# A change to a kernel

A Trainium2 kernel in Tile. Each change is traced through the code before it is run; then its result is given, and at the end why.

## The inputs

From the reference program:

~~~python
D_MODEL = 1024
BATCH = 1
SEQ = 512
DEPTH = 1
D_MIX = D_MODEL
HEAD_DIM = 64
N_Q_HEADS = 8
N_KV_HEADS = 2
Q_PER_KV = N_Q_HEADS // N_KV_HEADS
D_ATTN = N_Q_HEADS * HEAD_DIM
D_CONV = D_MIX - D_ATTN
CONV_WIDTH = 31
WINDOW = 128
BLOCK = 128
N_BUCKETS = 32
MAX_EXACT = N_BUCKETS // 2
MAX_DISTANCE = 128
D_FF = int(math.ceil(8 * D_MODEL / 3 / 256) * 256)
EPS = 1e-6
D_Q = N_Q_HEADS * HEAD_DIM
D_KV = N_KV_HEADS * HEAD_DIM
D_IN = D_Q + 2 * D_KV + 2 * D_CONV
A_GROUPS = 4
A_GROUP_DIM = 128
A_WIDTH = A_GROUPS * A_GROUP_DIM
CHUNK = 128
N_HEADS = 4
HEAD_DIM_2 = 128
B_WIDTH = N_HEADS * HEAD_DIM_2
KV_LATENT = 256
ROT_DIM = HEAD_DIM_2 // 4
IDX_HEADS = 4
IDX_DIM = 64
IDX_ROT = IDX_DIM // 4
TOPK_MAX = 256
Q_BLOCK = 128
ROPE_THETA = 500000.0
N_BRANCHES = 2
PEER_HEADS = 8
PEER_KEY_DIM = 256
PEER_HALF = PEER_KEY_DIM // 2
N_KEYS = 128
N_EXPERTS = N_KEYS * N_KEYS
PEER_TOPK = 16
PEER_BLOCK = 128
IN_WIDTH = sum(SPLITS)
_drawn_inputs = setup_inputs
def setup_inputs(seed=0):
    out = dict(first_inputs(seed))
    for name, value in second_inputs(seed + 1).items():
        if name != "x":
            out[name + "_2"] = value
    return out
def setup_inputs(seed=0):
    import zlib
    import numpy as np
    out = dict(_drawn_inputs(seed))
    spreads = {}
    factors = {'conv_ln_b': 3.159,
     'attn_sinks': 7.174,
     'norm1_g_2': 5.615,
     'v_norm_g_2': 25.198,
     'v_norm_b_2': 24.584,
     'spatial_b_2': 2.785,
     'kv_norm_g_2': 8.0,
     'q_norm_g_2': 8.0,
     'k_norm_g_2': 8.0,
     'norm2_g_2': 56.396}
    for name, (base, spread) in spreads.items():
        noise = np.random.default_rng([zlib.crc32(name.encode()), seed]).standard_normal(out[name].shape)
        drawn = base * np.exp(spread * noise) if base else spread * noise
        out[name] = __import__('jax').numpy.asarray(drawn.astype(out[name].dtype))
    for name, factor in factors.items():
        out[name] = (out[name] * factor).astype(out[name].dtype)
    return out
~~~

## The kernel

This version passes the check below. Parts that the changes do not touch are left out, as marked.

~~~python
import math
from contextlib import ExitStack
import numpy as np
import concourse.bass as bass
import concourse.tile as tile
from concourse import mybir
from concourse._compat import with_exitstack
F32 = mybir.dt.float32
F32R = mybir.dt.float32r
F16 = mybir.dt.float16
I32 = mybir.dt.int32
U32 = mybir.dt.uint32
AF = mybir.ActivationFunctionType
OP = mybir.AluOpType
AX = mybir.AxisListType
PSUM = bass.MemoryType.PSUM
DRAM = bass.MemoryType.DRAM
EPS = 1e-6
NEG = -1.0e30
GBUFS = 3
R_US = 3.0
TOP_US = 4.0
# ... lines 23 to 36 stand in the diff
    c2 = math.floor((2 * math.pi - c1) * 2.0 ** 19) / 2.0 ** 19
    return c1, c2, float(np.float32(2 * math.pi - c1 - c2))
TWO_PI = _two_pi()
PI_LO = float(np.nextafter(np.float32(math.pi), np.float32(0)))
@with_exitstack
def tile_layers(ctx: ExitStack, tc: tile.TileContext, A: dict, out: bass.AP):
    nc = tc.nc
    V, S, T, G = nc.vector, nc.scalar, nc.tensor, nc.gpsimd
    def pool(name, bufs=1, stack=ctx, **kw):
        return stack.enter_context(tc.tile_pool(name=name, bufs=bufs, **kw))
    consts = pool("consts")
    keep = pool("keep")
    ring = pool("ring")
    small = pool("small", bufs=4)
    ps = pool("ps", bufs=4, space=PSUM)
    def bank(tag):
        return ps.tile([128, 512], F32, tag=tag, name="bank_" + tag)
# ... lines 54 to 57 left out
    ident = cst[:, C_ID:C_ID + 128]
# ... lines 59 to 62 left out
    oneD = consts.tile([128, 128], F32)
    G.memset(oneD, 1.0 / 512)
    gvec = A["gvec"]
    def bcast_row(pl, src, off, n, name):
        t = pl.tile([128, n], F32, name=name)
        nc.scalar.dma_start(t, bass.AP(tensor=src.tensor, offset=src.offset + off, ap=[[0, 128], [1, n]]))
# ... lines 69 to 91 left out
    pace = [None]
    lead = [None]
    normed = [None]
    turned = [None]
# ... lines 96 to 109 left out
    def next_unit(n=1024, after=(None, None)):
        u = unit(wt[wpos[0]], n, after)
        wpos[0] += 1
        return u
    def split(hi, lo, src):
        a = S.copy(hi, src).ins
        return a, V.tensor_tensor(lo, src, hi.bitcast(F32), op=OP.subtract).ins
    def mm3(o, lh, ll, rh, rl, start, stop):
        T.matmul(o, lh, rh, start=start, stop=False)
        T.matmul(o, lh, rl, start=False, stop=False)
        T.matmul(o, ll, rh, start=False, stop=stop)
    def rsqrt(ssq, scale, shape, after=None):
# ... lines 122 to 126 left out
    def norm(wk, src, g_b, xs=None, after=(None, None)):
# ... lines 128 to 133 left out
        normed[0] = V.scalar_tensor_tensor(xs, src, r, g_b, op0=OP.mult, op1=OP.mult).ins
        return xs
    def to_T(xs, hi, lo, tb):
        for hf in range(2):
            pt = bank("b")
            for k in range(4):
                T.transpose(pt[:, k * 128:(k + 1) * 128], xs[:, (hf * 4 + k) * 128:(hf * 4 + k + 1) * 128], ident)
            turned[0] = split(hi[:, tb, hf * 4:hf * 4 + 4, :], lo[:, tb, hf * 4:hf * 4 + 4, :],
                              pt.rearrange("p (k t) -> p k t", k=4))
    def proj_T(u, xhi, xlo, nk=8, c0=0, o=None):
        o = bank("a") if o is None else o
        for k in range(nk):
            mm3(o, u[0][:, c0 + k * 128:c0 + (k + 1) * 128], u[1][:, c0 + k * 128:c0 + (k + 1) * 128],
                xhi[:, :, k, :], xlo[:, :, k, :], k == 0, k == nk - 1)
        return o
    def proj_tok(os, chi, clo, tbs, ntot, start_k, us, kper, ncol):
        for j, u in enumerate(us):
            for tb in tbs:
                for kk in range(kper):
                    k = start_k + j * kper + kk
                    if k >= ntot:
# ... lines 155 to 164 stand in the diff
                for k in range(8):
                    mm3(res[i][:, hf * 256:(hf + 1) * 256], us[i][0][:, k * 128:(k + 1) * 128], us[i][1][:, k * 128:(k + 1) * 128],
                        xhi[:, 2 * hf:2 * hf + 2, k, :], xlo[:, 2 * hf:2 * hf + 2, k, :], k == 0, k == 7)
            yield 0.0
    def chain(*gs):
        for g_ in gs:
            yield from g_
    def zipped(*gs):
        gs = list(gs)
        while gs:
            for g_ in list(gs):
                t = next(g_, None)
                if t is None:
                    gs.remove(g_)
                else:
                    yield t
    def advance(gen, us):
        while us > 0:
            c = next(gen, None)
            if c is None:
                return 0.0
            if c == 0.0:
                return 0.0
            us -= c
        return us
    def transition(wk, src, nk, gp, gn, xhi, xlo, first, after=None, pre=None):
# ... lines 191 to 201 left out
        for tb in range(4):
# ... lines 203 to 210 left out
        last = None
        for tb in range(4):
# ... lines 213 to 215 left out
            if gp is not None:
# ... lines 217 to 221 left out
                for hf, o in enumerate((os0[tb], os1[tb])):
                    sl = slice(hf * 512, hf * 512 + 512)
                    V.scalar_tensor_tensor(xs[:, sl], o, r, g_post[:, sl], op0=OP.mult, op1=OP.mult)
                V.tensor_tensor(h[tb], h[tb], xs, op=OP.add)
                last = norm(wk, h[tb], g_next, xs)
            else:
                V.tensor_tensor(h[tb][:, 512:], h[tb][:, 512:], os1[tb], op=OP.add)
                last = norm(wk, h[tb], g_next, after(tb))
        next(first)
        to_T(last, xhi, xlo, 3)
        for _ in first:
            pass
    stc = ExitStack()
    pc = pool("cat", stack=stc, side="right")
    cathi = pc.tile([128, 4, 8, 128], F32R, name="cathi")
    catlo = pc.tile([128, 4, 8, 128], F32R, name="catlo")
    stx = ExitStack()
    px1 = pool("x1", stack=stx)
    xhi = px1.tile([128, 4, 8, 128], F32R, name="xhi")
    xlo = px1.tile([128, 4, 8, 128], F32R, name="xlo")
    with ExitStack() as st:
        wk = pool("b1n", stack=st, side="right")
        g_b = bcast_row(wk, gvec, 0, 1024, "g_pre")
# ... lines 245 to 251 stand in the diff
                next(first)
                for t2 in (2, 3):
                    nc.sync.dma_start(h[t2], A["x"][0, t2 * 128:(t2 + 1) * 128, :])
        for _ in first:
            pass
    with ExitStack() as st:
        pa = pool("b1a", stack=st)
        wk = pool("b1wk", stack=st)
        cw = pa.tile([128, 4, 34], F32, name="cw")
        nc.gpsimd.dma_start(cw, A["convp"])
        with tc.issue_after(pace[0]):
            V.tensor_scalar(cw[:, :, 0:31], cw[:, :, 0:31], 0.5, None, op0=OP.mult)
        acc = [pa.tile([128, 512], F32, name=f"acc{c}") for c in range(4)]
        def conv(c, a_ps, g_ps):
            sg = wk.tile([128, 512], F32, name="sg", bufs=2)
            S.activation(sg, g_ps, AF.Tanh, scale=0.5)
            hc = wk.tile([128, 542], F32, name="hc", bufs=3)
            V.memset(hc[:, :30], 0.0)
            V.scalar_tensor_tensor(hc[:, 30:], sg, 1.0, a_ps, op0=OP.add, op1=OP.mult)
            ac = acc[c]
            npe = N_PE_TAPS[c]
            if npe:
                cp = bank("b")
                last = pace[0]
                for j in range(npe):
                    dg = wk.tile([128, 128], F32, name="dg", bufs=3)
# ... lines 278 to 296 stand in the diff
        nc.gpsimd.dma_start(cst1, A["cst1"])
        sink = pa.tile([128, 8], F32, name="sink")
        nc.gpsimd.dma_start(sink, bass.AP(tensor=A["attn_sinks"].tensor, offset=A["attn_sinks"].offset, ap=[[0, 128], [1, 8]]))
        rb = pt_.tile([32, 8], F32, name="rb")
# ... lines 301 to 303 left out
        bps = bank("b")
        T.matmul(bps[:8, :383], rb, oh, start=True, stop=True)
        bsb = pt_.tile([8, 383], F32, name="bsb")
        S.copy(bsb, bps[:8, :383])
        dpool = pool("b1d", stack=st, space=DRAM)
        bdr = dpool.tile([8, 383], F32, name="bdr")
        nc.gpsimd.dma_start(bdr, bsb)
        bias = pa.tile([128, 8, 256], F32, name="bias")
# ... lines 312 to 314 left out
        for j in range(4):
            rev = pt_.tile([128, 2, 256], F32, name="rev", bufs=2)
            nc.gpsimd.dma_start(rev, bass.AP(tensor=bap.tensor, offset=bap.offset + 2 * j * 383, ap=[[1, 128], [383, 2], [1, 256]]))
# ... lines 318 to 322 left out
        at = pool("b1at", stack=st, side="right")
# ... lines 324 to 327 left out
        for dst in [qT[:, c, :] for c in range(4)] + [kT, vT]:
# ... lines 329 to 335 left out
        def att1(b):
            k0 = 0 if b else 128
            sas = [at.tile([128, 4, 256], F32, name="sa", bufs=SA_BUFS) for _ in range(2)]
            for cp in range(2):
                sp = [bank("b").rearrange("p (c k) -> p c k", c=2) for _ in range(2)]
                for c in range(2):
                    for n in range(2):
                        T.matmul(sp[n][:, c, k0:], qT[n * 64:(n + 1) * 64, 2 * cp + c, b * 128:(b + 1) * 128],
                                 kT[n * 64:(n + 1) * 64, (b - 1) * 128 + k0:(b + 1) * 128], start=True, stop=True)
                for n in range(2):
                    h0 = n * 4 + cp * 2
                    V.scalar_tensor_tensor(sas[n][:, 2 * cp:2 * cp + 2, k0:], sp[n][:, :, k0:], 0.125, bias[:, h0:h0 + 2, k0:],
                                           op0=OP.mult, op1=OP.add)
                yield 1.3
            op_ = bank("a")
            for n in range(2):
                sa, sk = sas[n], sink[:, n * 4:n * 4 + 4]
                m = small.tile([128, 4], F32, name="m")
                V.tensor_reduce(m, sa[:, :, k0:], axis=AX.X, op=OP.max)
# ... lines 355 to 358 left out
                V.tensor_tensor(es, sk, m, op=OP.subtract)
                S.activation(es, es, AF.Exp)
                den = small.tile([128, 4], F32, name="den")
                for c in range(4):
                    S.activation(sa[:, c, k0:], sa[:, c, k0:], AF.Exp, bias=nm[:, c:c + 1], accum_out=den[:, c:c + 1])
                yield 1.5
                V.tensor_tensor(den, den, es, op=OP.add)
                V.reciprocal(den, den)
                for c in range(4):
                    S.mul(sa[:, c, k0:], sa[:, c, k0:], den[:, c:c + 1])
                yield 1.0
                kbs = [0, 1] if b else [1]
                for kb in kbs:
                    pt = bank("b")
                    for c in range(4):
                        T.transpose(pt[:, c * 128:(c + 1) * 128], sa[:, c, kb * 128:(kb + 1) * 128], ident)
                    pT = at.tile([128, 512], F32, name="pT", bufs=2)
                    S.copy(pT, pt)
                    T.matmul(op_[n * 64:(n + 1) * 64, :], vt[:, b - 1 + kb, n * 64:(n + 1) * 64], pT,
                             start=(kb == kbs[0]), stop=(kb == 1))
                yield 0.5
            split(cathi[:, b, 0:4, :], catlo[:, b, 0:4, :], op_.rearrange("p (c t) -> p c t", c=4))
            yield 0.7
        av = chain(zipped(att1(0), att1(1)), zipped(att1(2), att1(3)))
        da = 0.0
        c23 = []
        for c in (2, 3):
            oa = proj_T(next_unit(), xhi, xlo)
            d = advance(cv, d + CONV_US)
            da = advance(av, da + ATT_US)
            og = proj_T(next_unit(), xhi, xlo)
            c23.append(conv(c, oa, og))
            d = advance(cv, d + CONV_US)
            da = advance(av, da + ATT_US)
        cv = chain(cv, zipped(*c23))
        while True:
            n1 = next(cv, None)
            da = advance(av, da + ATT2_US)
            if n1 is None:
                break
        for _ in av:
            pass
        mu = bank("b")
        for c in range(4):
            T.matmul(mu, oneD, acc[c], start=(c == 0), stop=(c == 3))
        src1 = (lambda tb, k: cathi[:, tb, k, :]), (lambda tb, k: catlo[:, tb, k, :])
        os0 = [bank("a") for _ in range(4)]
        proj_tok(os0, *src1, range(4), 8, 0, [next_unit()], 2, 512)
        var = bank("b")
        for c in range(4):
            V.tensor_tensor(acc[c], acc[c], mu, op=OP.subtract)
            sq = wk.tile([128, 512], F32, name="sg", bufs=2)
            S.activation(sq, acc[c], AF.Square)
            for tb in range(4):
                T.matmul(var[:, c * 4 + tb:c * 4 + tb + 1], sq[:, tb * 128:(tb + 1) * 128], oneD[:, 0:1], start=True, stop=True)
        v4 = small.tile([128, 4], F32, name="v4")
        V.tensor_reduce(v4, var[:, 0:16].rearrange("p (c b) -> p b c", c=4), axis=AX.X, op=OP.add)
        r4 = rsqrt(v4, 1.0, [128, 4])
        S.activation(small.tile([128, 1], F32, name="warm"), r4[:, 0:1], AF.Silu)
        rdg = wk.tile([128, 4, 128], F32, name="rdg")
        for tb in range(4):
            V.tensor_scalar(rdg[:, tb, :], ident, r4[:, tb:tb + 1], None, op0=OP.mult)
        rs = bank("b")
        T.matmul(rs, ones, rdg.rearrange("p b t -> p (b t)"), start=True, stop=True)
        proj_tok(os0, *src1, range(4), 8, 2, [next_unit()], 2, 512)
        for c in range(4):
            V.tensor_tensor(acc[c], acc[c], rs, op=OP.mult)
            sl = wk.tile([128, 512], F32, name="sg", bufs=2)
            S.activation(sl, acc[c], AF.Silu, bias=cw[:, c, 33:34], scale=cw[:, c, 32:33])
            split(xhi[:, :, c, :], xlo[:, :, c, :], sl.rearrange("p (b t) -> p b t", b=4))
        for mm in range(2):
            u = next_unit()
            for m2 in range(2):
                o = proj_T(u, xhi, xlo, nk=4, c0=m2 * 512, o=bank("b"))
                split(cathi[:, :, 4 + mm * 2 + m2, :], catlo[:, :, 4 + mm * 2 + m2, :], o.rearrange("p (b t) -> p b t", b=4))
    stx.close()
    stx = ExitStack()
    px2 = pool("x2", stack=stx)
    xhi = px2.tile([128, 4, 8, 128], F32R, name="xhi")
    xlo = px2.tile([128, 4, 8, 128], F32R, name="xlo")
    with ExitStack() as st:
        wk = pool("tr1", stack=st)
        pr = []
        transition(wk, src1, 8, 1, 2, xhi, xlo, proj_first(xhi, xlo, pr), pre=(os0, 2))
    stc.close()
    stc = ExitStack()
    pc = pool("hid", stack=stc, side="right")
    hdhi = pc.tile([128, 22, 512], F32R, name="hdhi")
    hdlo = pc.tile([128, 22, 512], F32R, name="hdlo")
    with ExitStack() as st:
        wk = pool("ffs", stack=st)
        for f in range(22):
            if f < 2:
                pg, pu = pr[2 * f], pr[2 * f + 1]
            else:
                pg = proj_T(next_unit(), xhi, xlo)
                pu = proj_T(next_unit(), xhi, xlo)
            sg = wk.tile([128, 512], F32, name="sg", bufs=2)
            S.activation(sg, pg, AF.Silu)
            V.tensor_tensor(sg, sg, pu, op=OP.mult)
            split(hdhi[:, f, :], hdlo[:, f, :], sg)
            if f == 8:
                rope_tables()
    stx.close()
    stx = ExitStack()
    px3 = pool("x3", stack=stx)
    xhi = px3.tile([128, 4, 8, 128], F32R, name="xhi")
    xlo = px3.tile([128, 4, 8, 128], F32R, name="xlo")
    chi = lambda tb, k: xhi[:, tb, k, :]
    clo = lambda tb, k: xlo[:, tb, k, :]
    ios = []
    def index_proj():
        us = [next_unit(870 if j < 2 else 580) for j in range(3)]
        for tb in range(4):
            ios.append(bank("a"))
            proj_tok(ios, chi, clo, [tb], 8, 0, us, 3, 290)
            if tb == 2:
                yield
        yield
    with ExitStack() as st:
        wk = pool("tr2", stack=st)
        transition(wk, (lambda tb, k: hdhi[:, k, tb * 128:(tb + 1) * 128],
                        lambda tb, k: hdlo[:, k, tb * 128:(tb + 1) * 128]), 22, 3, 4, xhi, xlo, index_proj())
    stc.close()
    stb = ExitStack()
    b2 = pool("b2", stack=stb)
    yahi = b2.tile([128, 4, 4, 128], F32R, name="yahi")
    yalo = b2.tile([128, 4, 4, 128], F32R, name="yalo")
    qT2 = b2.tile([128, 4, 512], F32, name="qT2")
    kT2 = b2.tile([128, 512], F32, name="kT2")
    vv = b2.tile([128, 4, 128], F32, name="vv")
    masks = [cst[:, C_CAUS:C_CAUS + 128]] + [b2.tile([128, (b + 1) * 128], F32, name=f"mask{b}") for b in range(1, 4)]
    gts = b2.tile([128, 2 * N_GATE, 512], F32, name="gts")
    sti = ExitStack()
    pi = pool("b2i", stack=sti, side="right")
    stw = ExitStack()
    wk = pool("b2w", stack=stw, side="right")
# ... lines 496 to 511 left out
    def index_block(tb):
# ... lines 513 to 517 left out
        pt = bank("b")
# ... lines 519 to 526 left out
        for h2 in range(2):
# ... lines 528 to 531 left out
            for hh in range(2):
                rl = wk.tile([128, 512], F32, name="rl", bufs=2)
                S.activation(rl[:, :n], lp[hh][:, :n], AF.Relu, scale=0.125)
                k = 2 * h2 + hh
                if k == 0:
                    V.tensor_scalar(sc, rl[:, :n], wi[:, b, 0:1], 0.0, op0=OP.mult, op1=OP.add)
                else:
                    V.scalar_tensor_tensor(sc, rl[:, :n], wi[:, b, k:k + 1], sc, op0=OP.mult, op1=OP.add)
        G.affine_select(out=sc[:, b * 128:], in_=sc[:, b * 128:], pattern=[[-1, 128]], compare_op=OP.is_ge,
                        fill=-3.0e38, base=0, channel_multiplier=1)
    for tb in range(4):
        S.copy(idx[tb][:, 0:290], ios[tb][:, :290])
    us = [next_unit(870 if j < 2 else 580) for j in range(3)]
    for tb in range(4):
        os = {tb: bank("a")}
        proj_tok(os, chi, clo, [tb], 8, 0, us, 3, 290)
        S.copy(idx[tb][:, 290:580], os[tb][:, :290])
        index_block(tb)
    def topk(b):
        sc = masks[b]
        for r_ in range(16):
            m8 = small.tile([128, 8], F32, name="m8")
            V.max(out=m8, in_=sc)
            V.match_replace(out=sc, in_to_replace=m8, in_values=sc, imm_value=-3.3e38)
# ... lines 556 to 562 stand in the diff
    ukv = next_unit(512)
    for tb in range(4):
        ckv = idx[tb][:, 0:256]
        cn = wk.tile([128, 256], F32, name="cn")
        s1 = small.tile([128, 1], F32, name="ssq1")
        S.activation(cn, ckv, AF.Square, accum_out=s1)
        r = rsqrt(s1, 1.0 / 256, [128, 1])
        V.scalar_tensor_tensor(cn, ckv, r, kvg, op0=OP.mult, op1=OP.mult)
        pt = bank("b")
# ... lines 572 to 577 stand in the diff
        d = advance(tk, d + TOPK_US)
    for tb in range(4):
        kv = bank("b")
        for k in range(2):
            mm3(kv[:, :256], cnhi[:, tb, k], cnlo[:, tb, k], ukv[0][:, k * 256:(k + 1) * 256],
                ukv[1][:, k * 256:(k + 1) * 256], k == 0, k == 1)
        S.copy(vv[:, tb, :], kv[:, 128:256])
        qk = wk.tile([128, 5, 128], F32, name="qk", bufs=2)
        s5 = small.tile([128, 5], F32, name="s5")
        for hh in range(4):
            S.activation(qk[:, hh, :], qb[tb][:, hh * 128:(hh + 1) * 128], AF.Square, accum_out=s5[:, hh:hh + 1])
        S.activation(qk[:, 4, :], kv[:, :128], AF.Square, accum_out=s5[:, 4:5])
        r = rsqrt(s5, 1.0 / 128, [128, 5])
        for hh in range(4):
            V.scalar_tensor_tensor(qk[:, hh, :], qb[tb][:, hh * 128:(hh + 1) * 128], r[:, hh:hh + 1], qkg[:, 0:128],
# ... lines 593 to 598 stand in the diff
        S.copy(qT2[:, :, tb * 128:(tb + 1) * 128], pt.rearrange("p (a t) -> p a t", a=4))
        pt = bank("b")
        T.transpose(pt[:, :128], qk[:, 4, :], ident)
        S.copy(kT2[:, tb * 128:(tb + 1) * 128], pt[:, :128])
    stw.close()
    sti.close()
    stp = ExitStack()
# ... lines 606 to 611 stand in the diff
        for hh in range(4):
            sp = bank("b")
            T.matmul(sp[:, :n], qT2[:, hh, b * 128:n], kT2[:, :n], start=True, stop=True)
            V.scalar_tensor_tensor(sa[:, hh, :n], sp[:, :n], 128.0 ** -0.5, masks[b], op0=OP.mult, op1=OP.add)
        yield 2.0
        nm = small.tile([128, 4], F32, name="nm4")
        V.tensor_reduce(nm, sa[:, :, :n], axis=AX.X, op=OP.max)
        V.tensor_scalar(nm, nm, -1.0, None, op0=OP.mult)
        den = small.tile([128, 4], F32, name="den4")
        for hh in range(4):
            S.activation(sa[:, hh, :n], sa[:, hh, :n], AF.Exp, bias=nm[:, hh:hh + 1], accum_out=den[:, hh:hh + 1])
        yield 2.0
        V.reciprocal(den, den)
        for hh in range(4):
            V.tensor_scalar(sa[:, hh, :n], sa[:, hh, :n], den[:, hh:hh + 1], None, op0=OP.mult)
        yield 1.0
        ob = bank("b")
        for kb in range(b + 1):
            pt = bank("b")
            for hh in range(4):
                T.transpose(pt[:, hh * 128:(hh + 1) * 128], sa[:, hh, kb * 128:(kb + 1) * 128], ident)
            pT = wa.tile([128, 512], F32, name="pT", bufs=2)
            S.copy(pT, pt)
            T.matmul(ob, vv[:, kb, :], pT, start=(kb == 0), stop=(kb == b))
        split(ybhi[:, b], yblo[:, b], ob.rearrange("p (a t) -> p a t", a=4))
        yield 1.0
    stw = ExitStack()
    wk = pool("b2g", stack=stw)
# ... lines 640 to 648 left out
    vbk = [bank("a") for _ in range(4)]
    for j in range(4):
        proj_tok(vbk, chi, clo, range(4), 8, 2 * j, [next_unit()], 2, 512)
        d = advance(tk, d + TOPK_US)
    vn = []
    for tb in range(4):
        gv = wk.tile([128, 512], F32, name=f"gv{tb}")
        S.activation(gv, vbk[tb], AF.Gelu_apprx_tanh)
        bst = small.tile([128, 6], F32, name="bst")
        V.bn_stats(bst, gv)
        mv = small.tile([128, 2], F32, name="mv")
        V.bn_aggr(mv, bst)
        r = rsqrt(mv[:, 1:2], 1.0, [128, 1])
        V.tensor_scalar(gv, gv, mv[:, 0:1], r, op0=OP.subtract, op1=OP.mult)
# ... lines 663 to 694 stand in the diff
    with ExitStack() as st:
        wk = pool("b2m", stack=st)
        mgr = [wk.tile([128, 512], F32, name=f"mg{m}") for m in range(8)]
        for m in range(8):
            if m < N_GATE:
                t1, t2 = gts[:, 2 * m, :], gts[:, 2 * m + 1, :]
            else:
                t1, t2 = [wk.tile([128, 512], F32, name=f"gx{j}", bufs=2) for j in range(2)]
                gate(t1)
                gate(t2)
            u = next_unit()
            pa_ = proj_T(u, yahi, yalo, nk=4, o=bank("b"))
            pb_ = proj_T(u, ybhi, yblo, nk=4, c0=512, o=bank("b"))
            V.scalar_tensor_tensor(t1, t1, 1.0, pa_, op0=OP.add, op1=OP.mult)
            V.scalar_tensor_tensor(t2, t2, 1.0, pb_, op0=OP.add, op1=OP.mult)
            V.tensor_tensor(mgr[m], t1, t2, op=OP.add)
        for m in range(8):
            x3 = mgr[m].rearrange("p (b t) -> p b t", b=4)
            S.activation(xhi[:, :, m, :], x3, AF.Copy, scale=0.5)
            V.scalar_tensor_tensor(xlo[:, :, m, :], x3, 0.5, xhi[:, :, m, :].bitcast(F32), op0=OP.mult, op1=OP.subtract)
    stb.close()
    stp.close()
    mghi, mglo = xhi, xlo
    px = pool("px", side="right")
    xhi = px.tile([128, 4, 8, 128], F32R, name="xhi")
    xlo = px.tile([128, 4, 8, 128], F32R, name="xlo")
    hn3 = h[0]
    gidx = px.tile([128, 128], I32, name="gidx")
# ... lines 723 to 732 stand in the diff
            nc.scalar.dma_start(h_dram[tb], h[tb])
        return hn3 if tb == 3 else None
    pr4 = []
    with ExitStack() as st:
        wk = pool("tr3", stack=st)
        transition(wk, (lambda tb, k: mghi[:, tb, k, :], lambda tb, k: mglo[:, tb, k, :]), 8, None, 5, xhi, xlo,
                   proj_first(xhi, xlo, pr4), xs4)
    stx.close()
    def u_block(i1, ap, tag):
        u = unit(A["ut"][i1])
        o = bank(tag)[:, :384]
        for k in range(8):
            mm3(o, u[0][:, k * 128:(k + 1) * 128], u[1][:, k * 128:(k + 1) * 128],
                xhi[:, 0:3, k, :], xlo[:, 0:3, k, :], k == 0, k == 7)
        S.activation(ap, o, AF.Gelu_apprx_tanh)
    def gather(table, k):
        r = pg.tile([128, 1024], F32, name="rows", bufs=GBUFS)
        G.indirect_dma_start(out=r, out_offset=None, in_=table,
                             in_offset=bass.IndirectOffsetOnAxis(ap=gidx[:, k:k + 1], axis=0))
        return r
    def gathered():
        for k in range(128):
            r = gather(A["peer_u"], k)
            with tc.issue_after(pace[0]):
                V.scalar_tensor_tensor(r, r, 1.0, hn3, op0=OP.mult, op1=OP.mult, accum_out=ga[:, k:k + 1])
            yield 1.2
        S.activation(ga, ga, AF.Gelu_apprx_tanh)
        V.tensor_tensor(ga, ga, ggate, op=OP.mult)
        for k in range(128):
            r = gather(A["peer_v"], k)
            with tc.issue_after(pace[0]):
                V.scalar_tensor_tensor(h[3], r, ga[:, k:k + 1], h[3], op0=OP.mult, op1=OP.add)
# ... lines 765 to 776 left out
    def routing(pr, tb):
# ... lines 778 to 783 left out
        for hh in range(0, 8, 4):
# ... lines 785 to 805 left out
        pt = bank("b")
# ... lines 807 to 819 left out
        sl = pr.tile([128, 2, 128], F32, name="slot")
# ... lines 821 to 824 left out
        V.tensor_reduce(gsu, ge, axis=AX.X, op=OP.add)
# ... lines 826 to 842 left out
        yield 2.0
        for ts in range(8):
            gt = pr.tile([128, 128, 16], F32, name="gt", bufs=2)
            for t8 in range(0, 16, 8):
                def of(j):
                    t = ts * 16 + t8
                    return sT[:, j, t:t + 8].rearrange("p (g q) -> p g q", g=2)[:, :, None, :].to_broadcast([128, 2, 128, 4])
                oh1 = pr.tile([128, 2, 128, 4], F16, name="oh1", bufs=2)
                oh2 = pr.tile([128, 2, 128, 4], F16, name="oh2", bufs=1)
                ohh = pr.tile([128, 2, 128, 4], F16, name="ohh", bufs=2)
                ohl = pr.tile([128, 2, 128, 4], F16, name="ohl", bufs=2)
# ... lines 854 to 858 left out
                for q in range(2):
                    gp = bank("b").rearrange("p (t i) -> p t i", t=4)
                    for j in range(4):
                        T.matmul(gp[:, j, :], ohh[:, q, :, j], oh1[:, q, :, j], start=True, stop=False)
# ... lines 863 to 871 stand in the diff
        ptop = pool("ptop", stack=st)
        tops = [(ptop.tile([128, 16, 16], F32, name=f"sv{tb}"), ptop.tile([128, 16, 16], U32, name=f"si{tb}")) for tb in range(4)]
        iota16 = ptop.tile([128, 128, 4], F16, name="iota16")
        V.tensor_copy(iota16, cst[:, C_IOTA:C_IOTA + 128][:, :, None].to_broadcast([128, 128, 4]))
# ... lines 876 to 878 left out
        V.tensor_copy(ident16, ident)
        st2 = ExitStack()
        pk = pool("pk", stack=st2)
# ... lines 882 to 885 left out
        def routed():
            while todo or not keyed:
                if todo:
                    yield from todo.pop(0)
# ... lines 890 to 895 stand in the diff
        keyed = []
        route = routed()
        d1 = d2 = 0.0
        for c4 in range(4):
            sb_ = [bank("b") for _ in range(4)]
            for j in range(4):
                hp = c4 * 4 + j
                qc = pk.tile([128, 512], F32, name="qc", bufs=2)
                S.copy(qc, pr4[j] if c4 == 0 else proj_T(next_unit(), xhi, xlo))
                for tb in range(4):
                    T.matmul(sb_[tb][:, j * 128:(j + 1) * 128], qc[:, tb * 128:(tb + 1) * 128], skT[:, hp, :],
                             start=True, stop=True)
                if c4:
                    d1 = advance(route, d1 + TOP_US)
            for tb in range(4):
                S.copy(sub[tb][:, c4 * 4:c4 * 4 + 4, :], sb_[tb].rearrange("p (a n) -> p a n", a=4))
            todo += [top_keys(sub[tb], tb, range(c4 * 4, c4 * 4 + 4)) for tb in (3, 0, 1, 2)]
        keyed.append(True)
        for n4 in range(0, len(SPILL), 4):
            ab = ptop.tile([128, 4, 384], F32, name="ab", bufs=2)
            for j in range(4):
                u_block(SPILL[n4 + j], ab[:, j, :], "a")
                d1 = advance(route, d1 + R_US)
                if ready:
                    d2 = advance(gat, d2 + G1_US)
            nc.scalar.dma_start(a_dram[n4 // 4], ab)
        for _ in route:
            pass
    with ExitStack() as st:
        pv = pool("pv", stack=st)
# ... lines 926 to 936 stand in the diff
                    state["al"] = pv.tile([128, 4, 384], F32, name="al", bufs=2)
                    nc.sync.dma_start(state["al"], a_dram[n // 4])
                av = state["al"][:, n % 4, :]
            else:
                av = pv.tile([128, 384], F32, name="av", bufs=2)
                u_block(i1, av, "b")
            a3 = av.rearrange("p (s t) -> p s t", t=16)
            V.tensor_tensor(a3, a3, state["gl"][:, :, i1 % 8, :], op=OP.mult)
            whi = pv.tile([128, 384], F32R, name="wvhi", bufs=4)
            wlo = pv.tile([128, 384], F32R, name="wvlo", bufs=4)
            split(whi, wlo, av)
            return whi, wlo
        ws = [prep(0), prep(1)]
        for i1 in range(128):
            if i1 + 2 < 128:
                ws.append(prep(i1 + 2))
            vu = unit(A["peer_v"][i1 * 128:(i1 + 1) * 128, :])
            w = ws[i1]
            for tb in range(3):
                for hf in range(2):
                    mm3(yb_[tb][hf], w[0][:, tb * 128:(tb + 1) * 128], w[1][:, tb * 128:(tb + 1) * 128],
                        vu[0][:, hf * 512:(hf + 1) * 512], vu[1][:, hf * 512:(hf + 1) * 512], i1 == 0, i1 == 127)
            state["debt"] = advance(gat, state["debt"] + G_US)
        for _ in gat:
            pass
        nc.sync.dma_start(out[0, 384:512, :], h[3])
        for tb in range(3):
            nc.sync.dma_start(h[tb], h_dram[tb])
        for tb in range(3):
# ... lines 966 to 972 stand in the diff
    if d < 16:
        return d
    big = 16 + int(np.float32(np.log(np.float32(d) / np.float32(16))) / np.float32(math.log(8.0)) * np.float32(16))
# ... lines 976 to 999 left out
def _pack(I):
    I = {k: np.asarray(v) for k, v in I.items()}
    A, U = {}, []
# ... lines 1003 to 1013 left out
    U.append(_chunk(w, ar(640, 768)))
# ... lines 1015 to 1018 left out
    for m in range(2):
        pw.append(np.concatenate([_chunk(w, ar((2 * m + j) * 128, (2 * m + j + 1) * 128))[:, :512] for j in range(2)], 1))
    rows = np.concatenate([np.concatenate([ar(c * 64, c * 64 + 64), ar((c + 4) * 64, (c + 5) * 64)]) for c in range(4)] + [ar(512, 1024)])
    w = I["w_out"][rows]
    def tok(w, ncol, kper):
        for n in range(w.shape[1] // ncol):
            for k in range(0, w.shape[0] // 128, kper):
                U.append(_chunk(w[k * 128:(k + kper) * 128], ar(n * ncol, (n + 1) * ncol)))
    tok(w, 512, 2)
    U[-6:-6] = pw
    for f in range(22):
        U.append(_chunk(I["w_gate"], ar(f * 128, f * 128 + 128)))
        U.append(_chunk(I["w_up"], ar(f * 128, f * 128 + 128)))
    tok(I["w_down"], 512, 2)
    w = I["w_in_2"][0]
# ... lines 1034 to 1042 stand in the diff
    for m in range(N_GATE):
        gate(m)
    for m in range(8):
        if m >= N_GATE:
            gate(m)
        U.append(np.concatenate([_chunk(I[n][0], ar(m * 128, m * 128 + 128))[:, :512] for n in ("w_a_out_2", "w_b_out_2")], 1))
    tok(I["w_o_2"][0], 512, 2)
    for c in range(16):
        U.append(_chunk(I["peer_wq_2"][0], ar(c * 128, c * 128 + 128)))
# ... lines 1052 to 1056 left out
    A["wt"] = np.ascontiguousarray(np.stack(U))
    A["x"] = I["x"]
    A["gvec"] = np.stack([I["mix_pre_g"], I["mix_post_g"], I["ffn_pre_g"], I["ffn_post_g"], I["norm1_g_2"][0], I["norm2_g_2"][0]])
# ... lines 1060 to 1081 left out
~~~

## The check

Each version is built for the chip and then run in the instruction-level simulator with its race detector on. The run must end, and the outputs must be finite and agree with the reference within bounds. A version can fail by a data race, a semaphore race, a deadlock, NaN or inf, wrong values, a read of memory that it has not written, or a refusal by the build. The simulator fills memory that was never written with NaN and refuses most reads of bytes that still belong to an earlier tile. Tile gives a tile its slot at its first write; tiles of one tag take their slots in the order in which the code first writes them, while other ready work may be reordered; a deadlock over slots is found when the kernel is built. The race detector takes semaphore waits and drains, with what follows from them, as order. Queue order serves between TensorE's matmuls and transposes, except in the row-tile case below; on another engine it does not order a compute instruction's write after an earlier compute instruction's read, whatever the distance. It also counts as data races, when nothing orders them, two engines on one PSUM bank and 32-partition quadrant, reads included; two matmuls from different row tiles of one tiling mode into one bank and quadrant; and two Pool instructions in which different Q7 cores both read or both write the same 16 partitions, the cores being counted from each operand's start partition. A wait on an engine's compute instruction covers its earlier compute instructions. Most reads of SBUF or PSUM bytes last written under another tensor's name are refused, padding included.

## Change 1, to the kernel above

~~~diff
--- before.py
+++ after.py
@@ -23,14 +23,17 @@
 G1_US = 0.8
 G_US = 2.0
 NSPILL = 72
-N_PE_TAPS = (0, 0, 8, 6)
+N_PE_TAPS = (0, 0, 0, 8)
 N_GATE = 5
 SA_BUFS = 4
 CONV_US = 4.4
-ATT_US = 1.5
+ATT_US = 2.0
 ATT2_US = 1.0
 TOPK_US = 3.2
-SPILL = [i for i in range(128) if (i * NSPILL) // 128 != ((i + 1) * NSPILL) // 128]
+ATT3_US = 6.0
+N_HEAD = 5
+N_RES = 2
+SPILL = [N_HEAD + i for i in range(128 - N_HEAD) if i * NSPILL // (128 - N_HEAD) != (i + 1) * NSPILL // (128 - N_HEAD)]
 MAGIC = 1.5 * 2.0 ** 23
 def _two_pi():
     c1 = 6.28125
@@ -155,10 +158,10 @@
                         continue
                     mm3(os[tb][:, :ncol], chi(tb, k), clo(tb, k), u[0][:, kk * ncol:(kk + 1) * ncol],
                         u[1][:, kk * ncol:(kk + 1) * ncol], k == 0, k == ntot - 1)
-    def proj_first(xhi, xlo, res, after=lambda i: (None, None)):
+    def proj_first(xhi, xlo, res, after=lambda i: (None, None), n=4):
         us = []
         for hf in range(2):
-            for i in range(4):
+            for i in range(n):
                 if hf == 0:
                     us.append(next_unit(after=after(i)))
                     res.append(bank("a"))
@@ -245,7 +248,7 @@
         nc.scalar.dma_start(cst, A["cst"])
         S.activation(small.tile([128, 1], F32, name="warm"), neghalf[:, 0:1], AF.Square)
         pr = []
-        first = proj_first(xhi, xlo, pr, lambda i: turned[0] if i else (None, normed[0]))
+        first = proj_first(xhi, xlo, pr, lambda i: turned[0] if i else (None, normed[0]), 2)
         for tb in range(4):
             to_T(norm(wk, h[tb], g_b, after=(None, normed[0]) if tb < 2 else (lead[0], pace[0])), xhi, xlo, tb)
             if tb == 1:
@@ -278,19 +281,20 @@
                     with tc.issue_after(last):
                         S.mul(dg, ident, cw[:, c, j:j + 1])
                     T.matmul(cp, dg, hc[:, j:j + 512], start=(j == 0), stop=(j == npe - 1))
-                part = wk.tile([128, 512], F32, name="part", bufs=2)
-                S.copy(part, cp)
+                S.activation(ac, cp, AF.Identity, bias=cw[:, c, 31:32])
             def taps():
-                V.tensor_scalar(ac, hc[:, 30:542], cw[:, c, 30:31], cw[:, c, 31:32], op0=OP.mult, op1=OP.add)
-                yield 0.6
-                for j in range(npe, 30):
+                if not npe:
+                    S.activation(ac, hc[:, 30:542], AF.Identity, bias=cw[:, c, 31:32], scale=cw[:, c, 30:31])
+                for j in range(npe, 31 if npe else 30):
                     V.scalar_tensor_tensor(ac, hc[:, j:j + 512], cw[:, c, j:j + 1], ac, op0=OP.mult, op1=OP.add)
                     yield 0.7
-                if npe:
-                    V.tensor_tensor(ac, ac, part, op=OP.add)
-                    yield 0.7
             return taps()
-        cv = zipped(conv(0, pr[0], pr[1]), conv(1, pr[2], pr[3]))
+        cv = conv(0, pr[0], pr[1])
+        d = 0.0
+        for _ in range(2):
+            pr.append(proj_T(next_unit(), xhi, xlo))
+            d = advance(cv, d + CONV_US)
+        cv = zipped(cv, conv(1, pr[2], pr[3]))
         stt = ExitStack()
         pt_ = pool("b1t", stack=stt, side="right")
         cst1 = pt_.tile([128, 384], F32, name="cst1")
@@ -556,7 +560,10 @@
             yield 2 * (60 + 128 * (b + 1)) / 960
         V.tensor_scalar(sc, sc, -3.2e38, NEG, op0=OP.is_gt, op1=OP.mult)
         yield 0.4
-    tk = chain(topk(1), topk(2), topk(3))
+    def att2s():
+        for b in range(4):
+            yield from att2(b)
+    tk = chain(topk(1), topk(2), topk(3), att2s())
     d = 0.0
     cnhi = pi.tile([128, 4, 2, 128], F32R, name="cnhi")
     cnlo = pi.tile([128, 4, 2, 128], F32R, name="cnlo")
@@ -572,6 +579,7 @@
         for j in range(2):
             T.transpose(pt[:, j * 128:(j + 1) * 128], cn[:, j * 128:(j + 1) * 128], ident)
         split(cnhi[:, tb], cnlo[:, tb], pt[:, :256].rearrange("p (a t) -> p a t", a=2))
+    uTs = [gts[:, 2 * N_GATE - 4 + g, :] for g in range(4)]
     qb = [bank("a") for _ in range(4)]
     for j in range(4):
         proj_tok(qb, chi, clo, range(4), 8, 2 * j, [next_unit()], 2, 512)
@@ -593,6 +601,8 @@
                                    op0=OP.mult, op1=OP.mult)
         V.scalar_tensor_tensor(qk[:, 4, :], kv[:, :128], r[:, 4:5], qkg[:, 128:256], op0=OP.mult, op1=OP.mult)
         rope(qk, tb, 0, 16, 5)
+        S.activation(uTs[tb], proj_T(next_unit(), xhi, xlo, o=bank("b")), AF.Gelu_apprx_tanh)
+        d = advance(tk, d + TOPK_US)
         pt = bank("b")
         for hh in range(4):
             T.transpose(pt[:, hh * 128:(hh + 1) * 128], qk[:, hh, :], ident)
@@ -606,6 +616,8 @@
     pat = pool("b2at", stack=stp, side="right")
     ybhi = pat.tile([128, 4, 4, 128], F32R, name="ybhi")
     yblo = pat.tile([128, 4, 4, 128], F32R, name="yblo")
+    sta = ExitStack()
+    wa = pool("b2aw", stack=sta, side="right")
     def att2(b):
         n = (b + 1) * 128
         sa = wa.tile([128, 4, 512], F32, name="sa", bufs=1)
@@ -663,32 +675,28 @@
         V.tensor_tensor(gv, gv, vg, op=OP.mult)
         V.tensor_tensor(gv, gv, vb, op=OP.add)
         vn.append(gv)
+    def gate(dst):
+        S.activation(dst, proj_T(next_unit(), xhi, xlo), AF.Tanh, scale=0.5)
+    for m in range(2):
+        gate(gts[:, m, :])
+        d = advance(tk, d + TOPK_US)
     for g in range(4):
-        pu = proj_T(next_unit(), xhi, xlo)
-        uT = wk.tile([128, 512], F32, name="uT", bufs=2)
-        S.activation(uT, pu, AF.Gelu_apprx_tanh)
         zb = bank("b")
         T.matmul(zb, ones[0:1, :], bs[:, g * 128:(g + 1) * 128][:, None, :].to_broadcast([1, 4, 128]),
                  start=True, stop=False)
         for tb in range(4):
             T.matmul(zb[:, tb * 128:(tb + 1) * 128], vn[tb][:, g * 128:(g + 1) * 128], wsT[:, g, :],
                      start=False, stop=(tb == 3))
+        uT = uTs[g]
         V.tensor_tensor(uT, uT, zb, op=OP.mult)
         split(yahi[:, :, g, :], yalo[:, :, g, :], uT.rearrange("p (b t) -> p b t", b=4))
+        gate(gts[:, 2 + g, :]) if 2 + g < 2 * N_GATE - 4 else None
         d = advance(tk, d + TOPK_US)
     stw.close()
-    sta = ExitStack()
-    wa = pool("b2aw", stack=sta, side="right")
-    def gate(dst):
-        S.activation(dst, proj_T(next_unit(), xhi, xlo), AF.Tanh, scale=0.5)
-    av = chain(att2(0), att2(1), att2(2), att2(3))
+    for m in range(2 * N_GATE - 4, 2 * N_GATE):
+        gate(gts[:, m, :])
+        d = advance(tk, d + ATT3_US)
     for _ in tk:
-        pass
-    for m in range(2 * N_GATE):
-        gate(gts[:, m, :])
-        for _ in range(2):
-            next(av, None)
-    for _ in av:
         pass
     sta.close()
     mg = []
@@ -723,10 +731,10 @@
     ggate = px.tile([128, 128], F32, name="ggate")
     ga = px.tile([128, 128], F32, name="ga")
     pg = pool("pg", side="right")
-    gres = px.tile([128, 24, 8, 16], F32, name="gres")
+    gres = []
     drp = pool("peerd", space=DRAM)
     h_dram = drp.tile([3, 128, 1024], F32, name="h_dram")
-    g_dram = drp.tile([15, 128, 24, 8, 16], F32, name="g_dram")
+    g_dram = drp.tile([16 - N_RES, 128, 24, 8, 16], F32, name="g_dram")
     a_dram = drp.tile([32, 128, 4, 384], F32, name="a_dram")
     def xs4(tb):
         if tb < 3:
@@ -863,9 +871,10 @@
                         T.matmul(gp[:, j, :], ohl[:, q, :, j], oh1[:, q, :, j], start=False, stop=True)
                     S.activation(gt[:, :, t8 + 4 * q:t8 + 4 * q + 4].rearrange("p i t -> p t i"), gp, AF.Copy, scale=2.0 ** -14)
                 yield 2.4
-            S.copy(gres[:, tb * 8 + ts], gt[:, 0:8, :])
+            for g in range(N_RES):
+                S.copy(gres[g][:, tb * 8 + ts], gt[:, 8 * g:8 * g + 8, :])
             nc.scalar.dma_start(g_dram[:, :, tb * 8 + ts].rearrange("g p i t -> p g (i t)"),
-                                gt[:, 8:, :].rearrange("p (g i) t -> p g (i t)", g=15))
+                                gt[:, 8 * N_RES:, :].rearrange("p (g i) t -> p g (i t)", i=8))
     gat = gathered()
     ready = []
     with ExitStack() as st:
@@ -890,6 +899,8 @@
                 else:
                     yield 0.0
             st2.close()
+            pres = pool("pres", side="right")
+            gres.extend(pres.tile([128, 24, 8, 16], F32, name=f"gres{g}") for g in range(N_RES))
             pr = pool("pr", stack=st)
             for tb in (3, 0, 1, 2):
                 yield from routing(pr, tb)
@@ -926,11 +937,11 @@
         yb_ = [[bank("a") for _ in range(2)] for _ in range(2)] + [[bank("b") for _ in range(2)]]
         state = {"debt": 0.0}
         def prep(i1):
-            if i1 == 0:
-                state["gl"] = gres
+            if i1 % 8 == 0 and i1 // 8 < N_RES:
+                state["gl"] = gres[i1 // 8]
             elif i1 % 8 == 0:
                 state["gl"] = pv.tile([128, 24, 8, 16], F32, name="gl", bufs=2)
-                nc.sync.dma_start(state["gl"], g_dram[i1 // 8 - 1])
+                nc.sync.dma_start(state["gl"], g_dram[i1 // 8 - N_RES])
             if i1 in SPILL:
                 n = SPILL.index(i1)
                 if n % 4 == 0:
@@ -966,7 +977,7 @@
             for hf in range(2):
                 sl = slice(hf * 512, hf * 512 + 512)
                 V.tensor_tensor(h[tb][:, sl], h[tb][:, sl], yb_[tb][hf], op=OP.add)
-            nc.sync.dma_start(out[0, tb * 128:(tb + 1) * 128, :], h[tb])
+                nc.sync.dma_start(out[0, tb * 128:(tb + 1) * 128, sl], h[tb][:, sl])
 C_ID, C_CAUS, C_INV, C_IOTA = 0, 128, 256, 304
 CST_W = 432
 def _bucket(d):
@@ -1034,9 +1045,9 @@
     tok(w[:, 1536:2116], 290, 3)
     U.append(_chunk(np.concatenate([I["w_uk_2"][0], I["w_uv_2"][0]], 1), ar(0, 256)))
     tok(w[:, 1024:1536], 512, 2)
-    tok(w[:, 512:1024], 512, 2)
     for g in range(4):
         U.append(_chunk(w, ar(g * 128, g * 128 + 128)))
+    tok(w[:, 512:1024], 512, 2)
     def gate(m):
         for j in range(2):
             U.append(_chunk(w, 2116 + j * 1024 + ar(m * 128, m * 128 + 128)))
~~~

### Trace

1. The diff, in order:
- Constants: `N_PE_TAPS` to (0,0,0,8), pacing numbers, `N_HEAD`, `N_RES`, a new `SPILL` list.
- `proj_first` takes `n`; the first call uses n=2, and two more `proj_T` calls (tag "a") follow `conv(0)`.
- `conv`: `part` is gone; ACT seeds `ac` with the bias; tap ranges change.
- `tk` also chains `att2s()`.
- `uTs` are slots 6..9 of `gts`, written in the q/k loop through a "b" bank.
- `wa` opens before `att2` and overlaps pool `b2g`; the gates move.
- `gres` becomes a list of two tiles in a late pool `pres`; `g_dram` has 14 groups.
- `prep` indexing, the output DMA per half, and `_pack` order.

2. Projection. Does n=2 change the number of `next(first)` trips? `yield 0.0` stands at the level of the `for i` loop, so there is one yield per `hf`, whatever n is. For hf=0, i=0,1 take units 0 and 1 and two "a" banks; hf=1 reuses `us[0]`, `us[1]`. Units 2 and 3 go to the two `pr.append(proj_T(next_unit(), ...))`, so `pr[2]`, `pr[3]` receive the units that they received before. At most four "a" banks are live. The x tiles are complete, since `for _ in first` and the last `to_T` come earlier in the code.

3. Conv arithmetic. For c=0..2, npe=0: `ac = hc[:,30:542]*cw[30] + cw[31]`, then j=0..29, which makes 31 taps. For c=3: PE taps j=0..7 in `cp`, `ac = cp + cw[31]`, then j=8..30, the last reading columns 30..541 of the 542. That is 8+23=31. Every column 0..30 carries the 0.5 factor. Identity with [128,1] scale and bias is legal on ACT, which may read PSUM. `ac` passes from ACT to VectorE through the same tile, so Tile orders it. `ac` is written before the first accumulate in both branches, because `conv` issues the Identity itself when npe is set and `taps` issues it first otherwise.

4. Slots of "hc", bufs=3, four tiles. Can `conv(3)` block? Its memset needs the release of conv 0's `hc`, whose readers are VectorE taps that depend on neither conv 3 nor its bank. Conv 0 has 30×0.7=21 µs of taps and a head start of 2×4.4 before conv 1 joins. The pending taps are ready work with no edge to conv 3, so no cycle arises.

5. PSUM under `ATT_US`=2.0. Four advances give 8 µs. One pair of `att1` costs 2×9.3=18.6 µs (2.6+6+0.7 each), so at most two `op_` banks are live beside `oa` and `og`: four "a" slots. The `oa`,`og` of c=2 are freed by the Tanh and the multiply in `conv(2)`, which need no new "a" bank. `sa` needs 2×2=4 slots, equal to `SA_BUFS`. `sp` and `pt` are consumed inside their own segments.

6. `tk` before `att2` exists. Could a generator step reach `att2(b)` before the def? With one yield per round, `topk` costs 16×0.658+0.4, 16×0.925+0.4, 16×1.19+0.4, about 45.6 µs. The printed advances before the def are 4×3.2 in the q loop and 4×3.2 in the q/k loop: 25.6. After the def come 4×3.2 in the v loop (38.4), two gates (44.8), then the g loop (57.6), where `att2(0)` starts. By then `wa`, `ybhi`, `qT2`, `kT2` and `vv` all exist. `att2` is sequential, so `sa` with bufs=1 turns over one block at a time, and no "b" bank is held over a yield: `ob` is allocated and split in one segment. `for _ in tk` exhausts it before `sta.close()`.

7. Unit order. `_pack` now appends ukv, four q units, four u units (g=0..3), four v units, then gates 0..9. The code takes `ukv`, four in the `qb` loop, one per tb in the q/k loop, four in the `vbk` loop, two gates, four in the g loop (2+g = 2..5, all under 6), then 6..9. They match, with the destination equal to the gate number. tb=0..3 serves as g=0..3 for `uTs`, and each projection covers all 512 tokens, so the index is sound.

8. `gts` reuse. Slot 6+g holds u, is multiplied by `zb` in place, and is split into `yahi`/`yalo`. The gate for slot 6+g is issued after that loop; its ACT write follows VectorE and ACT reads of the same tile, an overlap that Tile tracks. Inside the loop the gate writes slot 2+g, in 2..5, disjoint from 6..9. In the q/k loop `kv`, the projection and two `pt` make four "b" tiles; each has a reader that needs no later one of them.

9. Pools. `pat` and `wa` are right, `b2g` left, so the closings are LIFO on each side. Space: `wa` is 8+4=12 KiB beside `b2g`; these with `b2` (52.5), `x3` (32) and `pat` (16) stay near the `hid` phase with its 88+32 KiB. `pres` adds 24 KiB where 12 stood, but only after `st2.close()` frees `pk`, which holds at least `qc` (4) and the tiles behind `sub`. The contents of `pr` and `ring` are partly unseen, so that total cannot be formed.

10. Peer part. `gres[g]` takes `gt[:, 8g:8g+8]`, g=0,1; DRAM takes `gt[:,16:]`, 112 = 14×8, matching `16 - N_RES`. The g-range is filled for tb*8+ts over the routed blocks, as the DRAM slice is. In `prep`, i1=0 and 8 select `gres[0]`, `gres[1]`; i1=16 loads group 0; i1=120 loads group 13. `gres` is extended before `routing` writes it and `prep` comes after `for _ in route`. `SPILL`: i*72//123 rises from 0 to 72 over 123 steps by at most one, so there are 72 entries from 6 up to 127, increasing; n=0 loads `a_dram[0]`, n=68 loads `a_dram[17]`, matching 18 stores. Heads 0..5 use `u_block(..., "b")`, with two "b" slots left beside `yb_[2]`.

11. Output. Each half is sent after the add into that half; the next add writes the other 512 columns, so the outgoing DMA reads undisturbed bytes. Both halves cover the row.

12. Weighing. No printed line gives an unordered access, a wrong index or a slot cycle. The riskiest new access is u parked in `gts` slots 6..9, later overwritten by gates; the code order of `split` before the last gate loop closes it. What remains is the unseen space total around `pres`. The forecast is a pass.

Verdict before the run: it passes the check (chance of passing: 84 in 100).

### Result

The version passed the check.

## Why change 1 passed

A near version was refused by the build:

~~~text
ValueError: Not enough space for pool "b1at" with 24 kb per partition, max_allocated=0 in MemoryType.SB. There was 21.84375 kb per partition left
  Pool allocated at kernel.py:50
  line 1130, in kernel: tile_layers(tc, aps, out)
~~~

From that version to this one (the hunks that bear on the fault; 8 others are left out):

~~~diff
--- before.py
+++ after.py
@@ -269,9 +265,4 @@
         with tc.issue_after(pace[0]):
             V.tensor_scalar(cw[:, :, 0:31], cw[:, :, 0:31], 0.5, None, op0=OP.mult)
-        cwp = [pa.tile([128, 4, 34], F32R, name=f"cw{p}") for p in range(2)]
-        with tc.issue_after(lead[0]):
-            S.copy(cwp[0], cw)
-        with tc.issue_after(pace[0]):
-            V.tensor_tensor(cwp[1], cw, cwp[0].bitcast(F32), op=OP.subtract)
         acc = [pa.tile([128, 512], F32, name=f"acc{c}") for c in range(4)]
         def conv(c, a_ps, g_ps):
@@ -283,28 +274,20 @@
             ac = acc[c]
             npe = N_PE_TAPS[c]
-            cp = bank("b") if npe else None
+            if npe:
+                cp = bank("b")
+                last = pace[0]
+                for j in range(npe):
+                    dg = wk.tile([128, 128], F32, name="dg", bufs=3)
+                    with tc.issue_after(last):
+                        S.mul(dg, ident, cw[:, c, j:j + 1])
+                    T.matmul(cp, dg, hc[:, j:j + 512], start=(j == 0), stop=(j == npe - 1))
+                S.activation(ac, cp, AF.Identity, bias=cw[:, c, 31:32])
             def taps():
-                S.activation(ac, hc[:, 30:542], AF.Identity, bias=cw[:, c, 31:32], scale=cw[:, c, 30:31])
-                for j in range(npe, 30):
+                if not npe:
+                    S.activation(ac, hc[:, 30:542], AF.Identity, bias=cw[:, c, 31:32], scale=cw[:, c, 30:31])
+                for j in range(npe, 31 if npe else 30):
                     V.scalar_tensor_tensor(ac, hc[:, j:j + 512], cw[:, c, j:j + 1], ac, op0=OP.mult, op1=OP.add)
                     yield 0.7
-                if npe:
-                    V.tensor_tensor(ac, ac, cp, op=OP.add)
-                    yield 0.7
-            def diag():
-                if npe:
-                    hh = wk.tile([128, 542], F32R, name="hch", bufs=1)
-                    hl = wk.tile([128, 542], F32R, name="hcl", bufs=1)
-                    split(hh, hl, hc)
-                for j in range(npe):
-                    dg = [wk.tile([128, 128], F32R, name=f"dg{p}", bufs=3) for p in range(2)]
-                    with tc.issue_after(lead[0]):
-                        S.mul(dg[0], ident, cwp[0][:, c, j:j + 1].bitcast(F32))
-                        S.mul(dg[1], ident, cwp[1][:, c, j:j + 1].bitcast(F32))
-                    mm3(cp, dg[0], dg[1], hh[:, j:j + 512], hl[:, j:j + 512], j == 0, j == npe - 1)
-                    yield 0.65
-            pe_taps.append(diag())
             return taps()
-        pe_taps = []
         cv = conv(0, pr[0], pr[1])
         d = 0.0
@@ -386,7 +369,6 @@
                 V.tensor_tensor(den, den, es, op=OP.add)
                 V.reciprocal(den, den)
-                dn = at.tile([128, 4, 128], F32, name="dn", bufs=2)
                 for c in range(4):
-                    S.mul(dn[:, c], ident, den[:, c:c + 1])
+                    S.mul(sa[:, c, k0:], sa[:, c, k0:], den[:, c:c + 1])
                 yield 1.0
                 kbs = [0, 1] if b else [1]
~~~

Space in the first attention phase is where the near version broke. Its message: pool "b1at" wanted 24 kb with 21.84375 kb left, so it was 2.16 KiB short. The 24 recounts from its tiles: `sa` 4 × 4 KiB, `pT` 2 × 2 KiB, and `dn` 2 × 2 KiB, which only that version has. It also carries two `cwp` tiles (544 B each), `hch` and `hcl` (2168 B each) and a second `dg` tag (3 × 512 B): about 6.8 KiB more in pools already open.

In this version `S.mul(sa[:, c, k0:], sa[:, c, k0:], den[:, c:c + 1])` scales in place, so "b1at" needs 20 KiB, less than even the near version had left. Change 1 itself shrinks the phase: `S.activation(ac, cp, AF.Identity, bias=cw[:, c, 31:32])` replaces `part`, 2 × 2 KiB. The rule, that a pool must fit the bytes left per partition, comes from the message.

The values hold because 8 PE taps and j = 8 to 30 make 31. The `_pack` order matches `next_unit`. The gates for `gts` slots 6 to 9 are issued after the `split` that reads the parked u. `pres` opens only after `st2.close()`. The near run tests none of these.

On a chip. No chip run of this version is shown, and a pass in the simulator leaves that open.

The trace in hindsight. No conclusion is false, but step 4 is incomplete: it names only VectorE taps as readers of conv 0's `hc`, while the ACT Identity in `taps` reads it too (`S.activation(ac, hc[:, 30:542], ...)`). That read has no edge to conv 3 either, so the step's conclusion holds. The forecast of a pass rests on step 3 (31 taps), step 7 (unit order), step 8 (slots 6 to 9 read before the gates) and step 10 (72 spill entries from 6 to 127, 14 groups); the recounts agree. Step 9 left the space around `pres` open because the totals of `pr` and `ring` are not printed; the build settles that it fits. Step 9 weighs `wa` and `pres` but not the "b1at" phase, where the near version failed; the removal of `part` noted in step 1 would have closed it. The contents of `b2g` also rested on left-out lines.

To carry over. When a change adds or removes scratch tiles (`part`, `dn`, `hch`) in pools that are open while a later pool is allocated, add tile bytes times bufs for that phase against the space left, not only for the pools the change moves.
